# A change to a kernel

A Trainium2 kernel in raw Bass. Each change is traced through the code before it is run; then its result is given, and at the end why.

## The inputs

From the reference program:

~~~python
D_MODEL = 1024
BATCH = 1
SEQ = 256
DEPTH = 2
CTX_LEN = 256
GRID_W = 64
EPS = 1e-6
SSM_WIDTH = 512
SSM_GROUP = 16
SSM_GROUPS = SSM_WIDTH // SSM_GROUP
SSM_STATE = 64
DT_MIN = 0.001
DT_MAX = 0.1
RET_WIDTH = 512
RET_HEADS = 4
RET_HEAD_DIM = RET_WIDTH // RET_HEADS
RET_CHUNK = 128
ROPE_BASE = 10000.0
PEER_HEADS = 8
PEER_NKEYS = 128
PEER_EXPERTS = PEER_NKEYS * PEER_NKEYS
PEER_DKEY = 128
PEER_TOPK = 16
PEER_BLOCK = 128
IN_COLS = SSM_WIDTH + 4 * RET_WIDTH + 2 * D_MODEL
IN_SPLITS = (SSM_WIDTH, SSM_WIDTH + RET_WIDTH, SSM_WIDTH + 2 * RET_WIDTH,
             SSM_WIDTH + 3 * RET_WIDTH, SSM_WIDTH + 4 * RET_WIDTH,
             SSM_WIDTH + 4 * RET_WIDTH + D_MODEL)
kernel_name = "hybrid_s5_retention_peer_diffusion_trunk"
~~~

The reference program's inputs, by name, type and shape:

~~~text
x: float32 [1, 256, 1024]
c: float32 [1, 1024]
ctx: float32 [1, 256, 1024]
c_ctx: float32 [1024]
w_mod: float32 [2, 1024, 6144]
b_mod: float32 [2, 6144]
norm1_g: float32 [2, 1024]
norm2_g: float32 [2, 1024]
w_in: float32 [2, 1024, 4608]
ssm_B_re: float32 [2, 32, 64, 16]
ssm_B_im: float32 [2, 32, 64, 16]
ssm_C_re: float32 [2, 32, 16, 64]
ssm_C_im: float32 [2, 32, 16, 64]
ssm_D: float32 [2, 512]
ssm_lam_re_f: float32 [2, 32, 64]
ssm_lam_im_f: float32 [2, 32, 64]
ssm_log_dt_f: float32 [2, 32]
ssm_lam_re_b: float32 [2, 32, 64]
ssm_lam_im_b: float32 [2, 32, 64]
ssm_log_dt_b: float32 [2, 32]
w_ssm_glu: float32 [2, 512, 2048]
ret_decay_f: float32 [2, 4]
ret_decay_b: float32 [2, 4]
w_ret_up: float32 [2, 512, 1024]
w_out: float32 [2, 1024, 1024]
peer_w_q: float32 [2, 1024, 1024]
peer_sub_keys: float32 [2, 8, 2, 128, 64]
peer_u: float32 [2, 16384, 1024]
peer_v: float32 [2, 16384, 1024]
final_norm_g: float32 [1024]
~~~

## The kernel

This version passes the check below. Parts that the changes do not touch are left out, as marked.

~~~python
import math
from contextlib import ExitStack
import concourse.bass as bass
import numpy as np
from concourse import mybir
P = 128
DM = 1024
KD = DM // P
CTX, SEQ = 256, 256
TL = CTX + SEQ
DEPTH = 2
SSM = 512
NT = 16
CT = SSM // P
RH = 4
GRID_W = 64
EPS = 1e-6
NH, NK, TOPK = 8, 128, 16
# ... lines 19 to 24 left out
FRONT_UNITS = 6
# ... lines 26 to 29 left out
F32R = mybir.dt.float32r
BF16 = mybir.dt.bfloat16
I32 = mybir.dt.int32
U32 = mybir.dt.uint32
# ... lines 34 to 40 stand in the diff
C_N = 757
NG, T8 = 32, 8
NC = TL // T8
M_T, M_COS, M_SIN, M_N = 0, NC, NC + SEQ, NC + 2 * SEQ
# ... lines 45 to 56 left out
for _l in range(DEPTH):
    STAGES += [("norm1", _l, 0), ("front", _l, 0), ("s5", _l, 0), ("ret", _l, 0), ("merge", _l, 0)]
# ... lines 59 to 82 left out
def units_of(stage):
    return {"mod": EARLY, "front": FRONT_UNITS + LATE * (stage[1] == 0), "s5": 4 * S5_ITER, "ret": DIST_UNIT,
# ... lines 85 to 91 left out
BASE = first_units()
# ... lines 93 to 117 left out
class Chain:
    def __init__(self, eng, sem):
        self.eng, self.sem, self.n, self.extra = eng, sem, 0, None
    def value(self):
        return self.n if self.extra is None else self.extra + self.n
    def link(self, ins):
        self.mark(ins)
        self.eng.wait_ge(self.sem, self.value())
    def mark(self, ins):
        ins.then_inc(self.sem, 1)
        self.n += 1
# ... lines 129 to 133 left out
def build_program(nc, a, until=None):
    stages = STAGES if until is None else STAGES[:until]
    ctx = ExitStack()
    with ctx:
        def sb(name, shape, dt=F32, on=ctx):
            return on.enter_context(nc.sbuf_tensor(name, shape, dt))
        def sem(name):
            return ctx.enter_context(nc.semaphore(name))
# ... lines 142 to 151 left out
        cst = sb("cst", [P, C_N])
        par = sb("par", [P, N_N])
        s5p = sb("s5p", [P, 6, LANES])
        lg = sb("lg", [P, DEPTH * 2 * RH])
# ... lines 156 to 164 left out
        mcol = sb("mcol", [P, 48], on=mix)
# ... lines 166 to 177 left out
        kT = sb("kT", [P, RH, TL], on=mix)
# ... lines 179 to 190 left out
        qT, gT, gsT, grT = pj[:, 0:4, :], pj[:, 4:8, :], pj[:, 8:16, :], pj[:, 16:24, :]
        sub = ExitStack()
# ... lines 193 to 196 left out
        sub = ExitStack()
# ... lines 198 to 201 left out
        sub = ExitStack()
# ... lines 203 to 229 left out
        sub = ExitStack()
        decay = sb("decay", [P, RH, 2, 512], on=sub)
        dtmp = sb("dtmp", [P, RH, 512], on=sub)
# ... lines 233 to 238 stand in the diff
        mL = sb("mL", [P, KD, TL], F32R, on=sub)
        sub.close()
        sub = ExitStack()
# ... lines 242 to 315 left out
        ps = ctx.enter_context(nc.psum_tensor("ps", [P, 8, 512], F32))
# ... lines 317 to 325 left out
        dve_own, act_own = sem("dve_own"), sem("act_own")
        cond_zero, cond_ready, mod_row, mod_col, mod_done = sem("cond_zero"), sem("cond_ready"), sem("mod_row"), sem("mod_col"), sem("mod_done")
        mod_out = sem("mod_out")
# ... lines 329 to 333 left out
        u2_ps, u2_copied, s_ps, s_taken, hx_ready = (
            sem("u2_ps"), sem("u2_copied"), sem("s_ps"), sem("s_taken"), sem("hx_ready"))
# ... lines 336 to 338 left out
        proj_out = sem("proj_out")
        phase_ready, table_ready = sem("phase_ready"), sem("table_ready")
        nth_ready = sem("nth_ready")
# ... lines 342 to 349 stand in the diff
        qr_ready, score_out, score_ready = sem("qr_ready"), sem("score_out"), sem("score_ready")
        exp_in, exp_out, pick_ready, pick_ps, pick_col = (
            sem("exp_in"), sem("exp_out"), sem("pick_ready"), sem("pick_ps"), sem("pick_col"))
# ... lines 353 to 369 left out
        ident = cst[:, C_ID:C_ID + P]
        hL = pj[:, 0:KD, 0:CTX]
        iota = cst[:, C_IOTA:C_IOTA + P]
        eps = cst[:, C_EPS:C_EPS + 1]
# ... lines 374 to 383 left out
        def slot(u, k, n):
            return ring[:, u % RING, 0:k * n].rearrange("p (k n) -> p k n", n=n)
# ... lines 386 to 409 left out
        def _(sp):
            sp.dma_start(cst[:, :], a["consts"]).then_inc(const_in, 16)
            sp.dma_start(par[:, :], a["params"]).then_inc(const_in, 16)
            sp.dma_start(xT[:, :, :], a["x_t"]).then_inc(const_in, 16)
            def load(u, src, i=None, per=0):
# ... lines 415 to 421 left out
                sp.dma_start(ring[:, u % RING, 0:w], src).then_inc(unit_in[u % RING], 16)
# ... lines 423 to 430 left out
            def load_in(l, k, i=None):
                e, n = BASE[("experts", l, 0)] + k, units_before(("experts", l, 0)) + k - RING
                if i is not None:
                    sp.wait_ge(a_ready, i * RING + (n + 1))
                    src = a["experts"][l, bass.ds(i * RING + k, 1)].rearrange("o p n -> (o p) n")
                else:
# ... lines 437 to 440 left out
                    src = a["experts"][l, k]
                sp.dma_start(ring[:, e % RING, 0:DM], src[:, 0:DM]).then_inc(u_in[e % RING], 16)
            def load_out(l, k, i=None):
                e = BASE[("experts", l, 0)] + k
                sp.wait_ge(used[e % RING], e // RING if i is None else i + e // RING)
                src = a["experts"][l, k] if i is None else a["experts"][l, bass.ds(i * RING + k, 1)].rearrange("o p n -> (o p) n")
                sp.dma_start(ring[:, e % RING, DM:2 * DM], src[:, DM:2 * DM]).then_inc(unit_in[e % RING], 16)
# ... lines 448 to 462 left out
            for st in stages:
# ... lines 464 to 475 left out
                elif kind == "s5":
                    def taps(i):
# ... lines 478 to 482 left out
                        for b in range(T8):
                            src = scratch.rearrange("(j r) g x -> r g j x", j=4)[0:16, :, :, 16 * b:16 * b + P]
                            dst = mk[16 * b:16 * b + 16, :, :].rearrange("p (g j) x -> p g j x", g=2)
                            sp.dma_start(dst, src).then_inc(m_in, 16)
# ... lines 487 to 503 left out
                elif kind == "route":
# ... lines 505 to 508 left out
                    half = next_mod(st)
# ... lines 510 to 543 left out
        def _(pool):
# ... lines 545 to 548 left out
            for st in stages:
# ... lines 550 to 592 left out
                elif kind == "ret" and l == 0:
                    pool.wait_ge(proj_out, 18)
                    pool.dma_start(xT[:, :, :], a["x_t"]).then_inc(x_again, 16)
        @block.tensor
        def _(pe):
            pe.wait_ge(const_in, 48)
            def mm(out, w, x, start, stop, **k):
                return pe.matmul(out, w, x, start=start, stop=stop, **k)
# ... lines 601 to 625 left out
            for st in stages:
# ... lines 627 to 640 left out
                elif kind == "front":
                    for k in range(FRONT_UNITS):
                        f = u + front_at(l, k)
                        arrived(pe, f)
                        if k >= 2:
                            pe.wait_ge(proj_out, 18 * l + k - 1)
                        b = 2 * (k % 2)
                        high, low = front_high_at(k), elo[:, f % RING, :]
                        pe.wait_ge(fwh_ready, FRONT_UNITS * l + k + 1)
                        if k < 4:
# ... lines 651 to 656 left out
                            if k == 0:
                                for part in range(3):
                                    if part == 1:
                                        pe.wait_ge(fwl_ready, FRONT_UNITS * l + 1)
# ... lines 661 to 667 left out
                            else:
                                pe.wait_ge(fwl_ready, FRONT_UNITS * l + k + 1)
# ... lines 670 to 673 left out
                        else:
                            pe.wait_ge(fwl_ready, FRONT_UNITS * l + k + 1)
# ... lines 676 to 682 left out
                        if l == 0:
                            if k == 1:
                                pe.wait_ge(proj_out, 1)
# ... lines 686 to 689 left out
                elif kind == "s5":
                    lo, hi = layer_width(l)
                    w_ = hi - lo
                    pe.wait_ge(proj_out, 18 * l + FRONT_UNITS)
                    def chunks(i):
                        n = 4 * l + i
                        pe.wait_ge(ys_ready, max(n - 1, 0))
# ... lines 697 to 702 left out
                    def weights(i, c):
                        n = 4 * l + i
                        pe.wait_ge(q_ready, n + 1)
                        if c == 0:
                            pe.wait_ge(s_taken, n)
# ... lines 708 to 735 left out
                    def read(i):
# ... lines 737 to 739 left out
                        for g in range(4):
                            for k in range(3):
                                for h_ in range(2):
                                    q = 4 * h_ + g
                                    w_, x_ = (u2[:, 0, q, :], mk[:, q, :]) if k == 0 else (hx[:, k - 1, q, :], gk[:, k - 1, q, 0:P])
                                    last = mm(ps[HALF * h_:HALF * h_ + HALF, 6, g * P:g * P + P], w_, x_, k == 0, k == 2)
                        last.then_inc(yn_ps, 1)
                    def columns(i):
# ... lines 748 to 751 left out
                        else:
                            pe.wait_ge(ys_ready, n)
                        for t in range(T8):
                            for h_ in range(2):
                                last = mm(ps[HALF * h_:HALF * h_ + HALF, 7, NC * t:NC * t + NC], ynat[:, t, :],
                                          ident[:, NC * h_:NC * h_ + NC], True, True)
                        last.then_inc(yt_ps, 1)
                    def side(k, i):
                        v = u + 4 * i + 1 + k
                        arrived(pe, v)
                        pe.wait_ge(proj_out, 18 * l + FRONT_UNITS + 3 * i + max(k - 1, 0))
                        b = 2 * (k % 2)
                        w = slot(v, 2 * KD, P)
# ... lines 765 to 768 left out
                        for j in range(2):
                            for c in range(KD):
                                if l:
                                    last = mm(ps[:, b + j, 0:w_], w[:, j * KD + c, :], hL[:, c, :],
                                              c == 0, c == KD - 1)
                                else:
                                    high, low = side_high_at(3 * i + k), elo[:, v % RING, :]
                                    s_ = slice((j * KD + c) * P, (j * KD + c + 1) * P)
                                    mm(ps[:, b + j, :], high[:, s_], hHi[:, c, :], c == 0, False)
# ... lines 778 to 783 stand in the diff
                    pe.wait_ge(mod_out, 1)
                    taps(0)
                    weights(0, 1)
                    for i in range(S5_ITER):
                        ahead = i + 1 < S5_ITER
# ... lines 789 to 793 left out
                        if ahead:
                            chunks(i + 1)
                        if not l:
                            side(1, i)
                        if ahead:
                            arrived(pe, u + 4 * (i + 1))
# ... lines 800 to 805 stand in the diff
                        if ahead:
                            weights(i + 1, 1)
                        side(2, i)
                        if ahead and not l:
# ... lines 810 to 825 stand in the diff
                        ob = ps[:, 6 + hd % 2, :]
                        for t in range(4):
                            last = mm(ob[:, CTX:TL], vN[:, t, hd * P:(hd + 1) * P], sd[:, hd % 2, t, :], t == 0, t == 3)
                        if lo == 0:
                            for t in range(2):
                                last = mm(ob[:, 0:CTX], vN[:, t, hd * P:(hd + 1) * P], sd[:, hd % 2, 4 + t, :],
# ... lines 832 to 838 stand in the diff
                            last = mm(ps[:, b + t // 2, (t % 2) * 256:(t % 2) * 256 + 256], kT[:, hd, t * P:(t + 1) * P],
                                      qT[:, hd, CTX:TL], True, True)
                        if lo == 0:
                            for t in range(2):
                                last = mm(ps[:, b + 2, t * 256:t * 256 + 256], kT[:, hd, t * P:(t + 1) * P],
                                          qT[:, hd, 0:CTX], True, True)
# ... lines 845 to 863 stand in the diff
                    def products(j, parts):
                        high, low = weights_of(j)
                        for part in parts:
                            xL = gL if part == 2 else uL
                            for c in range(CT):
                                s_ = slice((4 * part + c) * P, (4 * part + c + 1) * P)
                                o, xh, xl = ps[:, 2 * part + j % 2, 0:w_], ugH[:, CT * (part // 2) + c, lo:hi], xL[:, c, lo:hi]
                                if j == 0 and part == 2 and c % 2 == 0:
                                    pe.wait_ge(gl_ready, 2 * l + c // 2 + 1)
                                mm(o, high[:, s_], xh, c == 0, False)
                                mm(o, low[:, s_], xh, False, False)
                                last = mm(o, high[:, s_], xl, False, c == CT - 1)
# ... lines 876 to 883 stand in the diff
                        pe.wait_ge(m_ready, KD * l + j - 1)
                        products(j, (0, 1, 2))
                    for j in range(OUT_UNITS):
# ... lines 887 to 890 left out
                        for t in range(2):
                            o = ps[:, out_bank(j) + t, 0:w_]
                            for c in range(KD):
                                s_ = slice((t * KD + c) * P, (t * KD + c + 1) * P)
                                if j + t == 0:
                                    pe.wait_ge(ml_ready, KD * l + c + 1)
                                mm(o, high[:, s_], mH[:, c, 0:w_], c == 0, False)
                                mm(o, low[:, s_], mH[:, c, 0:w_], False, False)
                                last = mm(o, high[:, s_], mL[:, c, 0:w_], False, c == KD - 1)
                        last.then_inc(used[v % RING], 1)
                elif kind == "route":
                    p = passes_before(st)
                    def queries(k, u=u, p=p, h=h):
# ... lines 904 to 906 left out
                        w = slot(u + k, 2 * KD, P)
                        for j in range(2):
                            for c in range(KD):
                                if k + j == 0:
                                    pe.wait_ge(h_ready, KD * norms_before(("norm2", l, h)) + c + 1)
                                last = mm(ps[:, k % 2, j * 256:j * 256 + 256], w[:, j * KD + c, :], h2T[:, c, :],
                                          c == 0, c == KD - 1)
                        last.then_inc(used[(u + k) % RING], 1)
                    def scores(k, p=p):
# ... lines 916 to 918 left out
                        for tb in range(2):
                            for j in range(2):
                                last = mm(ps[:, 2 + 2 * (k % 2) + tb, j * 256:j * 256 + 256],
# ... lines 922 to 934 left out
                    half = next_mod(st)
                    if half is not None:
                        pe.wait_ge(cond_ready, 2 + half)
# ... lines 938 to 972 left out
                elif kind == "experts":
# ... lines 974 to 986 left out
                    def up(k, i):
                        v = u + k
                        pe.wait_ge(ulo_ready, i * RING + (ub + k + 1))
                        hi, lo_ = ehi[:, k % 2, :], elo[:, v % RING, 0:DM]
# ... lines 991 to 997 left out
                    def down(k, i, end=False):
# ... lines 999 to 1001 left out
                        hi, lo_ = ehi[:, 2 + k % 2, :], elo[:, v % RING, DM:2 * DM]
# ... lines 1003 to 1046 left out
        def _(act):
            own = Chain(act, act_own)
# ... lines 1049 to 1056 left out
            def stddev(st, rs, w):
                n = norms_before(st)
                act.wait_ge(mean_ready, n + 1)
                act.activation(rs[:, 0:w], ps[:, mean_bank(st), 0:w], ACT.Sqrt, bias=eps).then_inc(std_ready, 1)
            def shifted(st, dst, w, lo, row):
                n = norms_before(st)
                for k in range(KD):
                    act.wait_ge(h_scaled, KD * n + k + 1)
                    for hf in range(w // 256):
# ... lines 1066 to 1068 left out
                        src = d if row else scaled(st[1], k, s)
# ... lines 1070 to 1096 left out
            for st in stages:
                kind, l, h = st
                u = BASE[st]
                if kind == "mod":
# ... lines 1101 to 1105 left out
                    act.activation(sp_(S_DT), par[:, N_LAM + 128:N_LAM + 192], ACT.Exp).then_inc(s5_lam, 1)
# ... lines 1107 to 1109 left out
                    act.activation(sp_(S_COS), sp_(S_T2), ACT.Sin, scale=-1.0,
                                   bias=cst[:, C_HPI:C_HPI + 1]).then_inc(s5_trig, 1)
# ... lines 1112 to 1129 left out
                elif kind == "front":
# ... lines 1131 to 1136 left out
                    act.activation(r8[:, :], s5p[:, S_LR, l * NG:(l + 1) * NG], ACT.Exp, scale=8.0).then_inc(pow_trig, 1)
                    for k in range(FRONT_UNITS):
                        unit_used(act, u + front_at(l, k))
                        b = 2 * (k % 2)
                        if k < 4:
                            src = ps[:, b:b + 2, :].rearrange("p b (t c) -> p (b t) c", c=256)
                            if k < 2:
                                dst = unat[:, 16 * k:16 * k + 16, :, :].rearrange("p g r c -> p r g c")
                                src = src.rearrange("p r (g c) -> p r g c", c=16)
                            else:
                                dst = vN[:, :, (k - 2) * 256:(k - 1) * 256]
                        else:
                            dst, src = kT[:, 2 * k - 8:2 * k - 6, :], ps[:, b:b + 2, :]
                        if k == 0:
                            act.activation(dst[:, 0:2, :, :], ps[:, 0:2, 0:256].rearrange("p r (g c) -> p r g c", c=16), ACT.Copy)
                            act.activation(dst[:, 2:4, :, :], ps[:, 6:8, 0:256].rearrange("p r (g c) -> p r g c", c=16), ACT.Copy
                                           ).then_inc(proj_out, 1)
                        else:
                            act.activation(dst, src, ACT.Copy).then_inc(proj_out, 1)
# ... lines 1156 to 1162 left out
                    if l == 0:
                        act.wait_ge(mod_col, 2)
                        act.activation(mcol[:, :], ps[:, 6, 2 * 2 * KD:2 * 5 * KD], ACT.Copy).then_inc(mod_out, 1)
                elif kind == "s5":
                    lo, hi = layer_width(l)
                    w_ = hi - lo
                    def tables(i):
# ... lines 1170 to 1173 left out
                        own.link(act.activation(cos, phase[:, :, 0:16], ACT.Abs))
                        act.activation(cos, cos, ACT.Sin, scale=-TWO_PI_IN,
                                       bias=cst[:, C_HPI:C_HPI + 1])
                        act.activation(tab[:, 1, :, :].rearrange("p g (a b) -> p (g a) b", b=16), phase[:, :, 0:16], ACT.Sin, scale=TWO_PI_IN
# ... lines 1178 to 1183 left out
                    def taps_out(i):
# ... lines 1185 to 1187 left out
                        src = ps[:, 6, :].rearrange("p (g x) -> p g x", g=2)[:, :, 0:240]
                        act.activation(kbar[:, :, :], src, ACT.Copy).then_inc(k_copied, 1)
# ... lines 1190 to 1202 left out
                    def columns_out(i):
                        n = 4 * l + i
                        act.wait_ge(yt_ps, n + 1)
                        act.activation(uT[:, i, :].rearrange("p (c t) -> p c t", t=T8),
                                       ps[:, 7, :].rearrange("p (t c) -> p c t", t=T8), ACT.Copy).then_inc(ys_ready, 1)
                    def side_out(k, i):
                        unit_used(act, u + 4 * i + 1 + k)
                        b = 2 * (k % 2)
                        act.activation(pj[:, 6 * i + 2 * k:6 * i + 2 * k + 2, lo:hi], ps[:, b:b + 2, 0:w_],
                                       ACT.Copy).then_inc(proj_out, 1)
                        n = 3 * i + k + 2
                        if not l and n < 12:
# ... lines 1215 to 1220 stand in the diff
                    weights_out(0, 0)
                    taps_out(0)
                    weights_out(0, 1)
# ... lines 1224 to 1227 left out
                    for i in range(S5_ITER):
                        ahead = i + 1 < S5_ITER
# ... lines 1230 to 1233 left out
                        if ahead:
# ... lines 1235 to 1238 left out
                        if ahead and not l:
                            weights_out(i + 1, 0)
                        columns_out(i)
                        if ahead and l:
                            weights_out(i + 1, 0)
# ... lines 1244 to 1262 stand in the diff
                        merge_high(l, n)
                    act.wait_ge(proj_out, 18 * (l + 1))
                    act.activation(gT[:, :, lo:hi], gT[:, :, lo:hi], ACT.Silu).then_inc(gates_on, 1)
                    def copied(hd):
                        act.wait_ge(o_ps, l * RH + hd + 1)
                        act.activation(oT[:, hd, lo:hi], ps[:, 6 + hd % 2, lo:hi], ACT.Copy).then_inc(o_copied, 1)
                    def squared(half):
                        act.wait_ge(o_copied, RH * l + 2 * half + 2)
                        s_ = slice(2 * half, 2 * half + 2)
                        act.activation(osq[:, s_, lo:hi], oT[:, s_, lo:hi], ACT.Square).then_inc(osq_ready, 1)
# ... lines 1273 to 1279 stand in the diff
                    copied(2)
                    deviation(0)
                    copied(3)
                    squared(1)
                    deviation(1)
                    def out_high(half):
                        act.wait_ge(yr_ready, 2 * l + half + 1)
# ... lines 1287 to 1294 stand in the diff
                    def m_high(j):
                        act.wait_ge(m_ready, KD * l + j + 1)
                        act.activation(mH[:, j, 0:w_], mT[:, j, 0:w_], ACT.Copy).then_inc(mh_ready, 1)
                    act.wait_ge(yr_ready, 2 * (l + 1))
# ... lines 1299 to 1309 left out
                elif kind == "route":
# ... lines 1311 to 1316 left out
                    if l == DEPTH - 1:
                        act.wait_ge(h_ready, KD * (norms_before(("norm2", l, h)) + 1))
                        act.activation(h2d[:, :, :].rearrange("p c (s t) -> p c s t", s=2),
                                       h2T[:, :, 192:256].unsqueeze(2).to_broadcast([P, KD, 2, 64]), ACT.Copy
# ... lines 1321 to 1332 left out
                    half = next_mod(st)
                    if half is not None:
                        filled(cond1, 2 + half)
# ... lines 1336 to 1342 left out
                    act.activation(best[:, :, :, :], best[:, :, :, :], ACT.Exp).then_inc(exp_out, 1)
# ... lines 1344 to 1361 left out
                elif kind == "gates":
                    gb, ng = groups_before(st), dense_tokens(l) // 4
                    _, idxT, gate, _, _, _ = peer_tiles(l)
                    def columns(n):
                        count(act, gate_ps, gb + n + 2)
                        b, m = 4 + n % 4, n // 2
                        src = ps[:, b:b + 2, :].rearrange("p b (t n) -> p n b t", n=NK)
                        if l:
                            dst = gate[:, :, 4 * n:4 * n + 8].rearrange("p n (b t) -> p n b t", b=2)
                            act.activation(dst, src, ACT.Copy).then_inc(gate_ready, 2)
# ... lines 1372 to 1390 left out
                elif kind == "experts":
# ... lines 1392 to 1407 left out
                    def gathered(n, i):
# ... lines 1409 to 1411 left out
                        act.activation(gw[:, at], ga[:, at], ACT.Copy, scale=gval[:, from_]).then_inc(gw_ready, 1)
# ... lines 1413 to 1437 left out
        def _(dve):
            own = Chain(dve, dve_own)
# ... lines 1440 to 1458 left out
            def mod_tables(l, s0, s1, src, n_done):
                dve.wait_ge(mod_col, n_done)
                b = par[:, N_BMOD + 48 * l + KD * s0:N_BMOD + 48 * l + KD * s1].unsqueeze(2).to_broadcast([P, KD * (s1 - s0), 2])
                last = v.tensor_tensor(modT[:, l, s0:s1, :, :].rearrange("p s k c -> p (s k) c"),
                                       src.rearrange("p (a c) -> p a c", c=2), b, ALU.add)
                for n in range(2):
                    if s0 <= 3 * n + 1 < s1:
                        link(last)
                        g = par[:, N_G + 16 * l + 8 * n:N_G + 16 * l + 8 * n + 8].unsqueeze(2).to_broadcast([P, 8, 2])
                        link(v.tensor_scalar(gain[:, l, n, :, :], modT[:, l, 3 * n + 1, :, :], 1.0, None, ALU.add))
                        last = v.tensor_tensor(gain[:, l, n, :, :], gain[:, l, n, :, :], g, ALU.mult)
                last.then_inc(mod_done, 1)
                dve.wait_ge(mod_done, n_done)
            def front_low(l, k):
                r = (BASE[("front", l, 0)] + front_at(l, k)) % RING
                dve.wait_ge(fwh_ready, FRONT_UNITS * l + k + 1)
# ... lines 1475 to 1483 left out
            for st in stages:
# ... lines 1485 to 1574 left out
                elif kind == "s5":
                    lo, hi = layer_width(l)
# ... lines 1577 to 1640 left out
                    def states(i):
# ... lines 1642 to 1655 left out
                        v.tensor_tensor(x[1][:, :, 1:NC], sr, sin, ALU.mult).then_inc(s_taken, 1)
                        dve.wait_ge(s_taken, n + 1)
# ... lines 1658 to 1679 left out
                    for i in range(S5_ITER):
                        ahead, early = i + 1 < S5_ITER, l > 0 and i > 0
                        if ahead and early:
# ... lines 1683 to 1688 left out
                        if ahead:
# ... lines 1690 to 1695 left out
                        if ahead:
                            skip(i + 1)
                elif kind == "ret":
                    lo, hi = layer_width(l)
                    dist = slot(u, 4, 512)
                    arrived(dve, u)
                    dve.wait_ge(ys_ready, 4 * (l + 1))
                    for hd in range(RH):
                        b = (2 * l + 1) * RH + hd
                        last = v.tensor_scalar(dtmp[:, hd, :], dist[:, 1, :], lg[:, b:b + 1], None, ALU.mult)
                    link(last)
                    for hd in range(RH):
                        f = 2 * l * RH + hd
                        last = v.scalar_tensor_tensor(decay[:, hd, 0, :], dist[:, 0, :], lg[:, f:f + 1], dtmp[:, hd, :],
                                                      ALU.mult, ALU.add)
                    last.then_inc(decay_arg, 1)
                    for j, src in enumerate((qT, kT)):
# ... lines 1713 to 1719 stand in the diff
                        dve.wait_ge(roped, 2 * l + j + 1)
                    dve.wait_ge(decay_ready, l + 1)
# ... lines 1722 to 1728 stand in the diff
                        if hd >= 2:
                            dve.wait_ge(o_ps, l * RH + hd - 1)
                        for g, (bank, which) in enumerate(((0, 1), (1, 0), (2, 0))[:3 if lo == 0 else 2]):
                            last = v.scalar_tensor_tensor(
                                sd[:, hd % 2, 2 * g:2 * g + 2, :].rearrange("p a t -> p (a t)"), ps[:, b + bank, :],
                                scale, decay[:, hd, which, :], ALU.mult, ALU.mult)
                        last.then_inc(sd_ready, 1)
                        if hd == 1:
                            dve.wait_ge(uh_ready, l + 1)
                            v.tensor_tensor(uL[:, :, lo:hi], uT[:, :, lo:hi], ugH[:, 0:CT, lo:hi].bitcast(F32), ALU.subtract
# ... lines 1739 to 1760 stand in the diff
                    def m_low(j):
                        dve.wait_ge(mh_ready, KD * l + j + 1)
                        v.tensor_tensor(mL[:, j, 0:w_], mT[:, j, 0:w_], mH[:, j, 0:w_].bitcast(F32), ALU.subtract).then_inc(ml_ready, 1)
                    dve.wait_ge(gates_on, 2 * l + 2)
                    for j in range(MERGE_UNITS):
                        dve.wait_ge(sg_ready, KD * l + j + 1)
                        unit_used(dve, u + j)
                        own.mark(v.tensor_tensor(mt1[:, j % 2, 0:w_], ps[:, j % 2, 0:w_], sgb[:, j % 2, 0:w_], ALU.mult))
                        link(v.tensor_tensor(mt2[:, j % 2, 0:w_], ps[:, 4 + j % 2, 0:w_], grT[:, j, lo:hi], ALU.mult))
                        link(v.tensor_tensor(mt1[:, j % 2, 0:w_], mt1[:, j % 2, 0:w_], gsT[:, j, lo:hi], ALU.mult))
# ... lines 1771 to 1777 left out
                    for j in range(OUT_UNITS):
# ... lines 1779 to 1781 left out
                        for t in range(2):
                            for side in range(lo // CTX, 2):
                                k = 2 * j + t
                                xs = xT[:, k, CTX * side:CTX * side + 256]
                                last = v.scalar_tensor_tensor(
                                    xs, ps[:, out_bank(j) + t, CTX * side - lo:CTX * side - lo + 256],
                                    modT[:, l, 2, k, side:side + 1], xs, ALU.mult, ALU.add)
                        last.then_inc(x_ready, 1)
                elif kind == "route":
# ... lines 1791 to 1794 left out
                    for hd in range(NH + 1):
# ... lines 1796 to 1815 left out
                        if key:
                            one, two = top[:, :, 2 * hd, :], top[:, :, 2 * hd + 1, :]
                            for r0, r1, cols, at in CAND_ROWS:
                                n_, shape = (r1 - r0) * cols, [P, 2, r1 - r0, cols]
# ... lines 1820 to 1888 left out
                    half = next_mod(st)
# ... lines 1890 to 1909 left out
                elif kind == "experts":
# ... lines 1911 to 1934 left out
                    def step(k, i, ahead, first=0):
# ... lines 1936 to 1958 left out
                        parts = ((slice(128, 192), slice(0, 64)), (slice(0, 128), slice(64, 192))) if l else (
                            (slice(0, 384), slice(0, 384)),)
# ... lines 1961 to 1963 left out
                        if ahead:
                            u_low(k + 2, i)
                    def turns(first, n):
                        with dve.Fori(0, n) as i:
                            own.loop(i, 2 * RING)
                            for k in range(RING):
                                step(k, i, True, first)
                            own.end(n)
# ... lines 1972 to 1984 left out
                    for k in range(KD):
# ... lines 1986 to 1990 left out
                        for side in range(l, 2):
                            xs = xT[:, k, CTX * side:CTX * side + 256]
                            y_ = ps[:, 4 + k // 2, (k % 2) * 256:(k % 2) * 256 + 256] if l else ps[:, k, CTX * side:CTX * side + 256]
                            last = v.scalar_tensor_tensor(xs, y_, modT[:, l, 5, k, side:side + 1], xs, ALU.mult, ALU.add)
                        last.then_inc(x_ready, 1)
def constants():
# ... lines 1997 to 2003 stand in the diff
            c[k + 32, C_PERM + k] = -1.0
        else:
            c[k - 32, C_PERM + k] = 1.0
# ... lines 2007 to 2009 left out
    for lanes, drive, out in ((slice(0, HALF), k, k + 1), (slice(HALF, P), 7 - k, 8 - k)):
# ... lines 2011 to 2015 left out
    c[:, C_EPS] = EPS
# ... lines 2017 to 2019 left out
    c[:, C_HPI] = np.float32(1.5707962)
# ... lines 2021 to 2100 left out
~~~

## The check

Each version is built for the chip and then run in the instruction-level simulator with its race detector on. The run must end, and the outputs must be finite and agree with the reference within bounds. A version can fail by a data race, a semaphore race, a deadlock, NaN or inf, wrong values, a read of memory that it has not written, or a refusal by the build. The simulator fills memory that was never written with NaN and refuses most reads of bytes that still belong to an earlier tile. The race detector takes semaphore waits and drains, with what follows from them, as order. Queue order serves between TensorE's matmuls and transposes, except in the row-tile case below; on another engine it does not order a compute instruction's write after an earlier compute instruction's read, whatever the distance. It also counts as data races, when nothing orders them, two engines on one PSUM bank and 32-partition quadrant, reads included; two matmuls from different row tiles of one tiling mode into one bank and quadrant; and two Pool instructions in which different Q7 cores both read or both write the same 16 partitions, the cores being counted from each operand's start partition. A wait on an engine's compute instruction covers its earlier compute instructions. Most reads of SBUF or PSUM bytes last written under another tensor's name are refused, padding included.

## Change 1, to the kernel above

~~~diff
--- before.py
+++ after.py
@@ -34,7 +34,7 @@
 ALU = mybir.AluOpType
 ACT = mybir.ActivationFunctionType
 AX_X = mybir.AxisListType.X
-C_ID, C_ONES_D, C_ONES_H, C_IOTA, C_PERM, C_I16, C_EPS, C_HPI = 0, 128, 256, 384, 512, 640, 656, 657
+C_ID, C_ONES_D, C_STRIP, C_IOTA, C_PERM, C_I16, C_EPS, C_HPI = 0, 128, 256, 384, 512, 640, 656, 657
 C_SEL = 658
 C_POW, C_DIAG = 660, 677
 C_PAIR = 693
@@ -233,6 +233,7 @@
         sd = sb("sd", [P, 2, 6, 256], on=sub)
         oT = sb("oT", [P, RH, TL], on=sub)
         osq = sb("osq", [P, RH, TL], on=sub)
+        orow = sb("orow", [8, 2, P], on=sub)
         mwH = sb("mwH", [P, 2, SLOT], F32R, on=sub)
         sub.close()
         sub = ExitStack()
@@ -342,8 +343,8 @@
         rope_ps, roped = sem("rope_ps"), sem("roped")
         decay_arg, decay_ready = sem("decay_arg"), sem("decay_ready")
         score_ps, sd_ready, o_ps, o_copied = sem("score_ps"), sem("sd_ready"), sem("o_ps"), sem("o_copied")
-        osq_ready, omean_ready, ostd_ready, yr_ready, ys_ready = (
-            sem("osq_ready"), sem("omean_ready"), sem("ostd_ready"), sem("yr_ready"), sem("ys_ready"))
+        osq_ready, omean_ready, ostd_ready, orstd_ready, obc_ready, yr_ready, ys_ready = (
+            sem("osq_ready"), sem("omean_ready"), sem("ostd_ready"), sem("orstd_ready"), sem("obc_ready"), sem("yr_ready"), sem("ys_ready"))
         uh_ready, ul_ready, gh_ready, gl_ready = sem("uh_ready"), sem("ul_ready"), sem("gh_ready"), sem("gl_ready")
         mwh_ready, mwl_ready, mh_ready, ml_ready = sem("mwh_ready"), sem("mwl_ready"), sem("mh_ready"), sem("ml_ready")
         gates_on, sg_ready, m_ready, x_ready = sem("gates_on"), sem("sg_ready"), sem("m_ready"), sem("x_ready")
@@ -778,6 +779,16 @@
                                     mm(ps[:, b + j, :], low[:, s_], hHi[:, c, :], False, False)
                                     last = mm(ps[:, b + j, :], high[:, s_], hLo0[:, c, :], False, c == KD - 1)
                         last.then_inc(used[v % RING], 1)
+                    def rotated():
+                        pe.wait_ge(s_taken, 4 * (l + 1))
+                        pe.wait_ge(proj_out, 18 * l + FRONT_UNITS + 2)
+                        for j, src in enumerate((qT, kT)):
+                            if j:
+                                pe.wait_ge(ys_ready, 4 * (l + 1))
+                            for hd in range(RH):
+                                last = mm(ps[:, 4 + 2 * j + hd // 2, (hd % 2) * 256:(hd % 2) * 256 + 256],
+                                          cst[:, C_PERM:C_PERM + P], src[:, hd, CTX:TL], True, True)
+                            last.then_inc(rope_ps, 1)
                     chunks(0)
                     arrived(pe, u)
                     weights(0, 0)
@@ -800,6 +811,8 @@
                         if ahead and not l:
                             weights(i + 1, 0)
                         columns(i)
+                        if not ahead:
+                            rotated()
                         if ahead and l:
                             weights(i + 1, 0)
                             taps(i + 1)
@@ -810,16 +823,10 @@
                             taps(i + 1)
                 elif kind == "ret":
                     lo = layer_width(l)[0]
-                    pe.wait_ge(proj_out, 18 * (l + 1))
-                    for j, src in enumerate((qT, kT)):
-                        for hd in range(RH):
-                            last = mm(ps[:, 2 * j + hd // 2, (hd % 2) * 256:(hd % 2) * 256 + 256],
-                                      cst[:, C_PERM:C_PERM + P], src[:, hd, CTX:TL], True, True)
-                        last.then_inc(rope_ps, 1)
+                    pe.wait_ge(proj_out, 18 * (l + 1) - 1)
                     pe.wait_ge(roped, 2 * (l + 1))
                     pe.wait_ge(ys_ready, 4 * (l + 1))
                     def outs(hd):
-                        b = 3 * (hd % 2)
                         pe.wait_ge(sd_ready, l * RH + hd + 1)
                         if hd >= 2:
                             pe.wait_ge(o_copied, l * RH + hd - 1)
@@ -832,7 +839,9 @@
                                           t == 0, t == 1)
                         last.then_inc(o_ps, 1)
                     for hd in range(RH):
-                        b = 3 * (hd % 2)
+                        b = 3 * ((hd + 1) % 2)
+                        if hd == 1:
+                            pe.wait_ge(proj_out, 18 * (l + 1))
                         if hd >= 2:
                             pe.wait_ge(sd_ready, l * RH + hd - 1)
                         for t in range(4):
@@ -845,19 +854,28 @@
                         last.then_inc(score_ps, 1)
                         if hd >= 1:
                             outs(hd - 1)
+                    blocks = (TL - lo) // P
                     def means(half):
                         pe.wait_ge(osq_ready, 2 * l + half + 1)
-                        for hd in (2 * half, 2 * half + 1):
-                            last = mm(ps[:, hd, lo:TL], cst[:, C_ONES_H:C_ONES_H + P], osq[:, hd, lo:TL], True, True)
+                        for j in range(2 * blocks):
+                            hd, t = 2 * half + j // blocks, lo + (j % blocks) * P
+                            last = mm(ps[0:8, 3 + 3 * half, 0:P], cst[:, C_STRIP + 7 - j:C_STRIP + 15 - j], osq[:, hd, t:t + P],
+                                      j == 0, j == 2 * blocks - 1)
                         last.then_inc(omean_ready, 1)
+                    def spread(half):
+                        pe.wait_ge(orstd_ready, 2 * l + half + 1)
+                        for j in range(2 * blocks):
+                            t = lo + (j % blocks) * P
+                            last = mm(ps[:, 4 + 2 * half + j // blocks, t:t + P], ident[0:8, j:j + 1].to_broadcast([8, P]),
+                                      orow[:, half, :], True, True)
+                        last.then_inc(obc_ready, 1)
                     means(0)
                     outs(RH - 1)
-                    means(1)
+                    spread(0)
                 elif kind == "merge":
                     lo, hi = layer_width(l)
                     w_ = hi - lo
                     pe.wait_ge(ys_ready, 4 * (l + 1))
-                    pe.wait_ge(ostd_ready, 2 * (l + 1))
                     def weights_of(n):
                         pe.wait_ge(mwl_ready, (MERGE_UNITS + OUT_UNITS) * l + n + 1)
                         return mwH[:, n % 2, :], elo[:, (u + n) % RING, :]
@@ -876,8 +894,11 @@
                         if 2 in parts:
                             last.then_inc(used[(u + j) % RING], 1)
                     pe.wait_ge(ul_ready, l + 1)
-                    for j in range(2):
-                        products(j, (0, 1))
+                    products(0, (0,))
+                    means(1)
+                    products(0, (1,))
+                    spread(1)
+                    products(1, (0, 1))
                     for j in range(2):
                         products(j, (2,))
                     for j in range(2, MERGE_UNITS):
@@ -1215,6 +1236,15 @@
                             if n == 10:
                                 act.wait_ge(u2_ps, 4)
                             side_high(n)
+                    def decays():
+                        dist = slot(BASE[("ret", l, 0)], 4, 512)
+                        act.wait_ge(decay_arg, l + 1)
+                        act.activation(decay[:, :, 0, :], decay[:, :, 0, :], ACT.Exp)
+                        for hd in range(RH):
+                            f, b = 2 * l * RH + hd, (2 * l + 1) * RH + hd
+                            act.activation(decay[:, hd, 1, :], dist[:, 2, :], ACT.Exp, scale=lg[:, f:f + 1])
+                            last = act.activation(dtmp[:, hd, :], dist[:, 3, :], ACT.Exp, scale=lg[:, b:b + 1])
+                        last.then_inc(decay_ready, 1)
                     if l:
                         act.wait_ge(h_rebuilt, 1)
                     chunks_out(0)
@@ -1244,19 +1274,13 @@
                             taps_out(i + 1)
                         if ahead:
                             weights_out(i + 1, 1)
+                        else:
+                            decays()
                         side_out(2, i)
                         if ahead and not l:
                             taps_out(i + 1)
                 elif kind == "ret":
                     lo, hi = layer_width(l)
-                    dist = slot(u, 4, 512)
-                    act.wait_ge(decay_arg, l + 1)
-                    act.activation(decay[:, :, 0, :], decay[:, :, 0, :], ACT.Exp)
-                    for hd in range(RH):
-                        f, b = 2 * l * RH + hd, (2 * l + 1) * RH + hd
-                        act.activation(decay[:, hd, 1, :], dist[:, 2, :], ACT.Exp, scale=lg[:, f:f + 1])
-                        last = act.activation(dtmp[:, hd, :], dist[:, 3, :], ACT.Exp, scale=lg[:, b:b + 1])
-                    last.then_inc(decay_ready, 1)
                     act.wait_ge(ys_ready, 4 * (l + 1))
                     act.activation(ugH[:, 0:CT, lo:hi], uT[:, :, lo:hi], ACT.Copy).then_inc(uh_ready, 1)
                     for n in range(2):
@@ -1273,7 +1297,8 @@
                     def deviation(half):
                         act.wait_ge(omean_ready, 2 * l + half + 1)
                         s_ = slice(2 * half, 2 * half + 2)
-                        act.activation(osq[:, s_, lo:hi], ps[:, s_, lo:hi], ACT.Sqrt, bias=eps).then_inc(ostd_ready, 1)
+                        n_ = 2 * (hi - lo) // P
+                        act.activation(orow[0:n_, half, :], ps[0:n_, 3 + 3 * half, 0:P], ACT.Sqrt, bias=eps[0:n_, :]).then_inc(ostd_ready, 1)
                     copied(0)
                     copied(1)
                     squared(0)
@@ -1287,8 +1312,8 @@
                         s_ = slice(2 * half, 2 * half + 2)
                         act.activation(ugH[:, CT + 2 * half:CT + 2 * half + 2, lo:hi], gT[:, s_, lo:hi], ACT.Copy).then_inc(gh_ready, 1)
                     out_high(0)
+                    out_high(1)
                     act.activation(pj[:, 8:24, lo:hi], pj[:, 8:24, lo:hi], ACT.Sigmoid).then_inc(gates_on, 1)
-                    out_high(1)
                 elif kind == "merge":
                     lo, hi = layer_width(l)
                     w_ = hi - lo
@@ -1713,7 +1738,7 @@
                         dve.wait_ge(rope_ps, 2 * l + j + 1)
                         cos = mcst[:, M_COS:M_COS + 256].unsqueeze(1).to_broadcast([P, RH, 256])
                         sin = mcst[:, M_SIN:M_SIN + 256].unsqueeze(1).to_broadcast([P, RH, 256])
-                        pp = ps[:, 2 * j:2 * j + 2, :].rearrange("p b (a t) -> p (b a) t", a=2)
+                        pp = ps[:, 4 + 2 * j:6 + 2 * j, :].rearrange("p b (a t) -> p (b a) t", a=2)
                         own.mark(v.tensor_tensor(oT[:, :, 0:256], pp, sin, ALU.mult))
                         link(v.tensor_tensor(src[:, :, CTX:TL], src[:, :, CTX:TL], cos, ALU.mult))
                         v.tensor_tensor(src[:, :, CTX:TL], src[:, :, CTX:TL], oT[:, :, 0:256], ALU.add).then_inc(roped, 1)
@@ -1722,7 +1747,7 @@
                     v.tensor_tensor(decay[:, :, 1, :], decay[:, :, 1, :], dtmp[:, :, :], ALU.add).then_inc(used[u % RING], 1)
                     scale = P ** -0.5
                     for hd in range(RH):
-                        b = 3 * (hd % 2)
+                        b = 3 * ((hd + 1) % 2)
                         dve.wait_ge(score_ps, l * RH + hd + 1)
                         if hd == 0:
                             unit_used(dve, u)
@@ -1739,22 +1764,37 @@
                                             ).then_inc(ul_ready, 1)
                         if hd >= 2:
                             merge_low(l, hd - 2)
-                    for half in range(2):
+                    n_ = 2 * (hi - lo) // P
+                    def gated(half):
                         s_ = slice(2 * half, 2 * half + 2)
+                        dve.wait_ge(gates_on, 2 * l + 1)
+                        dve.wait_ge(o_copied, RH * l + 2 * half + 2)
+                        own.mark(v.tensor_tensor(gT[:, s_, lo:hi], oT[:, s_, lo:hi], gT[:, s_, lo:hi], ALU.mult))
+                    def inverse(half):
                         dve.wait_ge(ostd_ready, 2 * l + half + 1)
-                        dve.wait_ge(o_copied, RH * l + 2 * half + 2)
-                        link(v.reciprocal(osq[:, s_, lo:hi], osq[:, s_, lo:hi]))
-                        link(v.tensor_tensor(oT[:, s_, lo:hi], oT[:, s_, lo:hi], osq[:, s_, lo:hi], ALU.mult))
-                        dve.wait_ge(gates_on, 2 * l + 1)
-                        v.tensor_tensor(gT[:, s_, lo:hi], oT[:, s_, lo:hi], gT[:, s_, lo:hi], ALU.mult).then_inc(yr_ready, 1)
-                    if l == 0:
-                        dve.wait_ge(mod_out, 1)
-                        mod_tables(0, 2, 5, mcol[:, :], 2)
-                    for half in range(2):
+                        v.reciprocal(orow[0:n_, half, :], orow[0:n_, half, :]).then_inc(orstd_ready, 1)
+                    def normal(half):
+                        s_ = slice(2 * half, 2 * half + 2)
+                        dve.wait_ge(obc_ready, 2 * l + half + 1)
+                        dve.wait_ge(dve_own, own.value())
+                        v.tensor_tensor(gT[:, s_, lo:hi], gT[:, s_, lo:hi], ps[:, 4 + 2 * half:6 + 2 * half, lo:hi], ALU.mult
+                                        ).then_inc(yr_ready, 1)
+                    def out_low(half):
                         s_ = slice(2 * half, 2 * half + 2)
                         dve.wait_ge(gh_ready, 2 * l + half + 1)
                         v.tensor_tensor(gL[:, s_, lo:hi], gT[:, s_, lo:hi], ugH[:, CT + 2 * half:CT + 2 * half + 2, lo:hi].bitcast(F32),
                                         ALU.subtract).then_inc(gl_ready, 1)
+                    gated(0)
+                    inverse(0)
+                    normal(0)
+                    gated(1)
+                    inverse(1)
+                    out_low(0)
+                    normal(1)
+                    out_low(1)
+                    if l == 0:
+                        dve.wait_ge(mod_out, 1)
+                        mod_tables(0, 2, 5, mcol[:, :], 2)
                 elif kind == "merge":
                     lo, hi = layer_width(l)
                     w_ = hi - lo
@@ -1997,7 +2037,7 @@
     c = np.zeros((P, C_N), np.float32)
     c[:, C_ID:C_ID + P] = np.eye(P)
     c[:, C_ONES_D:C_ONES_D + P] = 1.0 / DM
-    c[:, C_ONES_H:C_ONES_H + P] = 1.0 / P
+    c[:, C_STRIP + 7] = 1.0 / P
     c[:, C_IOTA:C_IOTA + P] = np.arange(P)
     for k in range(P):
         if k % 64 < 32:
~~~

### Trace

1. Hunks in order.
- `C_ONES_H` becomes `C_STRIP` (256).
- New SBUF tile `orow` [8, 2, 128] in the scope of `decay`, `dtmp`, `sd`, `oT`, `osq`.
- New semaphores `orstd_ready`, `obc_ready`.
- PE: `rotated()` writes banks 4-5 (q) and 6-7 (k) in the last s5 trip, after `columns(i)`.
- PE ret: rope matmuls removed, first wait `proj_out` 18(l+1)-1, score base `b = 3*((hd+1)%2)`, full `proj_out` wait at hd 1.
- PE: `means(half)` writes `ps[0:8, 3+3*half, 0:P]`; `spread(half)` writes banks 4+2·half and 5+2·half.
- PE merge: `ostd_ready` wait removed; `means(1)`, `spread(1)` placed among `products`.
- ACT: decay block becomes `decays()`, called before `side_out(2, i)` of the last s5 trip; `deviation` writes `orow`; `out_high(1)` moves before the Sigmoid.
- DVE: rope reads banks 4-7; new `b`; tail split into `gated`, `inverse`, `normal`, `out_low`; `mod_tables` moved last.
- Constants: one column `C_STRIP+7` holds 1/128.

2. Names and shapes. `means`, `spread`, `blocks` are defined in the ret branch and called in the merge branch of the same function, where `l` and `lo` hold the same values. With lo = 0, blocks = 4 and j runs 0..7; with lo = 256, j runs 0..3. For j = 0 the weight is columns 263..270, nonzero at local column 0; for j = 7 it is 256..263, nonzero at local column 7. Output row j therefore receives the mean of block j, and the other rows add zero. `spread` uses `ident[0:8, j:j+1].to_broadcast([8, P])` as stationary operand, K = 8, M = 128, starting at partition 0 like `orow`. A step-0 stationary pattern is new; the Trainium skill, "TensorE: Matmul & The Clock Gate", admits column steps from -1,023 to 1,024 for the fast weight path and excludes fp32 from that path, so it neither forbids nor confirms this operand. Bank `4+2*half+j//blocks` holds head 2·half + j//blocks, matching the read in `normal`.

3. Does `decays()` deadlock? ACT waits `decay_arg >= l+1` inside s5. DVE increments it in ret after `arrived(dve, u)` and `ys_ready >= 4(l+1)`. `columns_out(3)` gives that increment and stands before `decays()` in ACT's order. The load of the dist unit (BASE ret = u+16 for S5_ITER = 4) waits for its ring slot; `RING` and the body of `load` are left out. If the slot were freed by PE's `side(2,3)`, that needs `rotated()` first, which waits `proj_out >= 18l+8`, `s_taken`, `ys_ready`, then `proj_out >= 18l+6+9+1 = 18l+16`, given by `side_out(0,3)`. None of these depends on `decays()`.

4. `rotated()` against earlier users of banks 4-7. `s_taken >= 4(l+1)` follows DVE's state reads of the last trip. `qT = pj[:, 0:4]` is written by `side_out(0,0)` and `side_out(1,0)`, counts 18l+7 and 18l+8; the wait is 18l+8. Bank 7 is read by `columns_out(3)`, closed by the `ys_ready` wait at j = 1. Bank 6, the `read(i)` output, is copied to `ynat` before `columns(3)` can use it; that copy's lines are left out. `kT` is covered by `proj_out >= 18l+6`.

5. Scores. hd 0 uses banks 3,4,5 after `roped >= 2(l+1)`, so DVE's rope reads of 4-7 are done. `side_out(2,3)` reads banks 0,1; hd 1 writes 0,1,2 after `proj_out >= 18(l+1)`, which includes it. `side_out(1,3)` reads banks 2,3 and is count 18l+17 provided it precedes `side_out(2,3)`; the first wait is 18l+17. hd 2 (banks 3-5) and hd 3 (0-2) wait `sd_ready` of hd 0 and hd 1. `outs(0)` into bank 6 follows `roped`.

6. `means(0)` into bank 3. The last reader is DVE at hd 2; `outs(2)` waited `sd_ready >= 4l+3` earlier on PE. `deviation(0)` reads bank 3 after `omean_ready`; the next writer is `products(1,(0,1))` (banks 1,3), after `spread(0)`'s wait on `orstd_ready`, which follows `ostd_ready`.

7. `spread(0)` into banks 4,5 comes after the same `sd_ready` wait. `normal(0)` reads them; the next writer is `products(j,(2,))`, whose `gl_ready >= 2l+1` follows `gh_ready`, `yr_ready` and so `normal(0)`.

8. Banks 6,7. `means(1)` waits `osq_ready >= 2l+2`, after `copied(2)` read bank 6. `spread(1)` waits `orstd_ready >= 2l+2`, after `deviation(1)` read bank 6 and, through `squared(1)`, after `copied(3)` read bank 7. `products(0,(0,))` into bank 0 follows `outs(3)`'s wait `sd_ready >= 4l+4`. Later out-projection banks wait `ml_ready`, downstream of `normal(1)`. The removed `ostd_ready` wait guarded banks 0-3, which `deviation` now touches only at bank 3 (step 6).

9. Row tiles. `spread` has K = 8 at row 0, `means` K = 128. Both `spread` calls sit on row tile 0, and `means(1)` is separated from `spread(1)` by the `orstd_ready` chain.

10. Waiting cycle in the tail? PE: `products(0,(0,))` needs `ul_ready` (DVE at hd 1) and `mwl_ready` 1 (`merge_low(l,0)` at hd 2); both precede `gated(0)`. ACT: `deviation(1)` needs `means(1)`, which needs `squared(1)`, earlier on ACT. DVE: `inverse(1)` needs `deviation(1)`; `out_low(0)` needs `out_high(0)`, which follows `deviation(1)` and needs `normal(0)`; `normal(1)` needs `spread(1)`; `out_high(1)` needs `normal(1)`. `products(1,..)` needs `merge_low(l,1)` at hd 3. The chain runs forward at each link.

11. Same-engine order on DVE. `gated` marks, `normal` waits `dve_own >= own.value()` before rewriting `gT`. `gated(1)` touches heads 2,3 only. `inverse` reads ACT's rows after `ostd_ready`. `oT` is read by `squared` and `gated`, written by neither now.

12. Who writes `orow` before `spread` reads it? `spread` reads `orow[:, half, :]`, all 8 partitions, with `ident[0:8, ...]`. `deviation` and `inverse` write `orow[0:n_]`, n_ = 2(hi-lo)/128. Layer 0 (lo = 0, hi = 512): n_ = 8, every row written. Layer 1 (`side in range(l, 2)`, `hL` of width 256, so lo = 256): n_ = 4, rows 0..3 only. Rows 4..7 hold what was last written to those bytes.

13. Do rows 4..7 still hold layer 0's `orow`? `orow` lives on a `sub` scope closed at `sub.close()`. The scopes that follow (`mL` and neighbours, then route, gates and expert tiles) are opened after each close and so reuse that space; the DVE's `ys_ready` wait before writing `dtmp` shows that the s5 tiles alias this scope too. Between layer 0's `spread(1)` and layer 1's `spread(0)` the merge, peer and s5 stages all write their own tiles. `orow` lies behind `decay` (16 KiB), `dtmp` (8), `sd` (12), `oT` (8), `osq` (8), at about 52 KiB into the scope, with `mwH` after it. The sizes of the aliasing tiles are left out, so the exact overwriter cannot be named. Any 128-partition tile spanning that kilobyte leaves partitions 4..7 under another tensor's name, and the matmul read of them is refused whatever the zero weights would do with the values.

14. `decays()` early writes. `decay` and `dtmp` are written by ACT after `decay_arg`, as before, and DVE had already written both tiles at that point. `dtmp` is overwritten after DVE's read, which the `decay_arg` instruction covers. `side_out(2,3)` writes `pj`, outside this scope.

15. Weighing. The semaphore counts and bank hand-overs of steps 3-11 close on printed waits, apart from a few left-out lines. The step-0 stationary operand is an open build risk without a rule against it. The fault that follows from printed indices is step 12: in layer 1 `spread(0)` reads four partitions of `orow` that this layer never writes, in space shared with other scopes. It is independent of schedule and survives only if no other tile covers that kilobyte. The forecast is a refused read of bytes belonging to another tile, at the first matmul of layer 1's `spread(0)`.

Verdict before the run: it reads memory that it has not written, or goes out of bounds (chance of passing: 27 in 100).

### Result

The version read memory that it had not written, or went out of bounds.

~~~text
RuntimeError: Attempt to read data for sbuf tensor orow (id: 62) accessed memory that's potentially conflicting with
  - u2 (line 139, 
~~~

## Trying a fix

Steps 12 and 13 found this fault. The message names `orow` as the tensor read and `u2` as the conflicting one; `u2` is the aliasing tile that step 13 could not name. `spread` must read only the `2 * blocks` rows, 4 in layer 1, that `deviation` and `inverse` write.

~~~diff
--- before.py
+++ after.py
@@ -867,6 +867,7 @@
                         for j in range(2 * blocks):
                             t = lo + (j % blocks) * P
-                            last = mm(ps[:, 4 + 2 * half + j // blocks, t:t + P], ident[0:8, j:j + 1].to_broadcast([8, P]),
-                                      orow[:, half, :], True, True)
+                            last = mm(ps[:, 4 + 2 * half + j // blocks, t:t + P],
+                                      ident[0:2 * blocks, j:j + 1].to_broadcast([2 * blocks, P]),
+                                      orow[0:2 * blocks, half, :], True, True)
                         last.then_inc(obc_ready, 1)
                     means(0)
~~~

In layer 1 both operands now cover partitions 0 to 3, exactly the rows written there, and `j` stays below 4, so the selected row is always inside. Layer 0 keeps 8 rows. The contraction of 4 still starts at partition 0, so the row tile should not move. No semaphore count or tile size changes. What remains is a second fault in layer 1 or in later stages that the refused read hid, such as a bank race. Chance of passing: 84 in 100.

The patched version passed the check.

The pass confirms that reading `2 * blocks` rows closes the refused read and that no second fault stood behind it in the simulator; the patched version was not run on a chip. It cures the fault, adds no wait and gives up no part of the change. Widening `n_` to 8 in `deviation` and `inverse` looks like another cure: `means` writes `ps[0:8, ...]` in both layers, rows 4..7 as zeros in layer 1.

## Why change 1 failed

The rule that decides the case is the check's: most reads of bytes last written under another tensor's name are refused, and this matmul's read of `orow` is one of them. A zero weight does not exempt the read.

Before the change no tile in this path had a partition range that varied by layer. `deviation` wrote `osq[:, s_, lo:hi]` on all partitions, and the reader took the same slice.

On a chip (not run), j runs 0..3 in layer 1, and those `ident` columns are zero in rows 4..7. Finite leftovers would add zero; a NaN or inf pattern would likely spoil the sum. The contents of those bytes are not printed, so harm is unsettled.

The trace in hindsight. Step 12 decided it, and step 13 supplied the overlap. The sizes in step 13 recount to 16 + 8 + 12 + 8 + 8 = 52 KiB.

Step 14 is false where it says that the DVE had already written both tiles: before `decay_arg` it writes `decay[:, hd, 0, :]` and `dtmp`, while `decay[:, hd, 1, :]` is first written by `decays()` itself. The patched version keeps that early write and passed, so this was not the fault.

Step 12 inferred lo = 256 without `layer_width`. Step 13 guessed the overlap from left-out tiles; the message confirms it. Steps 3, 4, 5 and 10 leaned on left-out lines (`load`, the copy to `ynat`, the order of `side_out(1,3)`, `merge_low`).

The patched version keeps the bank and semaphore order of those steps and the broadcast stationary operand of step 2, so the build accepts that operand and the check finds no deadlock or race there.

To carry over. When a change adds a tile whose written range, in partitions or in columns, differs between layers, compare every reader's slice with the writer's for each layer. A full slice against zero weights can still read another tensor's bytes where scopes share space.
